# A change to a kernel

A Trainium2 kernel in raw Bass. Each change is traced through the code before it is run; then its result is given, and at the end why.

## The inputs

From the reference program:

~~~python
D_MODEL = 1024
BATCH = 1
SEQ = 512
DEPTH = 2
GROUP_WIDTH = 256
MIX_WIDTH = 4 * GROUP_WIDTH
NORM_EPS = 1e-6
SSM_HEADS = 4
SSM_HEAD_DIM = 64
SSM_GROUPS = 2
SSM_STATE = 64
SSM_CONV = 4
SSM_CHUNK = 128
SSM_XBC = SSM_HEADS * SSM_HEAD_DIM + 2 * SSM_GROUPS * SSM_STATE
SSM_IN = GROUP_WIDTH + SSM_XBC + SSM_HEADS
LRU_BLOCKS = 4
LRU_BLOCK_DIM = 64
LRU_CONV = 4
LRU_C = 8.0
LRU_IN = 2 * GROUP_WIDTH
RWKV_HEADS = 4
RWKV_HEAD_DIM = 64
RWKV_DECAY_LORA = 64
RWKV_ICLR_LORA = 64
RWKV_GATE_LORA = 128
RWKV_GN_EPS = 64e-5
RWKV_IN = 3 * GROUP_WIDTH + RWKV_DECAY_LORA + RWKV_ICLR_LORA + RWKV_GATE_LORA
NSA_HEADS = 4
NSA_HEAD_DIM = 64
NSA_CMP_STRIDE = 16
NSA_CMP_LEN = 2 * NSA_CMP_STRIDE
NSA_CMP_HIDDEN = 256
NSA_SEL_BLOCK = 64
NSA_SEL_TOPN = 16
NSA_WINDOW = 512
NSA_Q_BLOCK = 128
NSA_FORCE = 1e4
NSA_IN = NSA_HEADS * NSA_HEAD_DIM + 6 * NSA_HEAD_DIM + 3 * NSA_HEADS
N_IN = SSM_IN + LRU_IN + RWKV_IN + NSA_IN
PEER_HEADS = 8
PEER_NKEYS = 128
PEER_KEY_DIM = 128
~~~

The reference program's inputs, by name, type and shape:

~~~text
x: float32 [1, 512, 1024]
mix_norm: float32 [2, 1024]
w_in: float32 [2, 1024, 2960]
w_out: float32 [2, 1024, 1024]
ssm_conv_w: float32 [2, 4, 512]
ssm_conv_b: float32 [2, 512]
ssm_dt_bias: float32 [2, 4]
ssm_a_log: float32 [2, 4]
ssm_d: float32 [2, 4]
ssm_norm: float32 [2, 256]
lru_conv_w: float32 [2, 4, 256]
lru_conv_b: float32 [2, 256]
lru_wa: float32 [2, 4, 64, 64]
lru_ba: float32 [2, 4, 64]
lru_wi: float32 [2, 4, 64, 64]
lru_bi: float32 [2, 4, 64]
lru_lambda: float32 [2, 256]
rwkv_mu: float32 [2, 1024]
rwkv_w0: float32 [2, 256]
rwkv_w2: float32 [2, 64, 256]
rwkv_a0: float32 [2, 256]
rwkv_a2: float32 [2, 64, 256]
rwkv_g2: float32 [2, 128, 256]
rwkv_kk: float32 [2, 256]
rwkv_ka: float32 [2, 256]
rwkv_rk: float32 [2, 4, 64]
rwkv_ln_w: float32 [2, 256]
rwkv_ln_b: float32 [2, 256]
nsa_cmp_pos: float32 [2, 2, 32, 64]
nsa_cmp_w1: float32 [2, 2, 2048, 256]
nsa_cmp_w2: float32 [2, 2, 256, 64]
ffn_norm: float32 [2, 1024]
peer_wq: float32 [2, 1024, 2048]
peer_keys: float32 [2, 8, 2, 128, 128]
peer_u: float32 [2, 16384, 1024]
peer_v: float32 [2, 16384, 1024]
final_norm: float32 [1024]
~~~

## The kernel

This version passes the check below. Parts that the changes do not touch are left out, as marked.

~~~python
import math
from contextlib import ExitStack, contextmanager
import numpy as np
import concourse.bass as bass
from concourse import mybir
F32 = mybir.dt.float32
F32R = mybir.dt.float32r
U32 = mybir.dt.uint32
ALU = mybir.AluOpType
ACT = mybir.ActivationFunctionType
AX = mybir.AxisListType
P = 128
SEQ = 512
# ... lines 14 to 21 left out
T_SMALL, T_R, T_K, T_V, T_WDAD, T_GD = 10, 11, 13, 15, 17, 18
T_Q, T_CMP, T_KSKW, T_VSVW = 19, 21, 22, 23
N_COLS = 24
LEAD = 4
SLOTS = 4
VEC = {}
# ... lines 28 to 40 left out
def stage(nc, *names):
    with ExitStack() as held:
        sems = {n: held.enter_context(nc.semaphore(n)) for n in names}
        with nc.Block() as block:
            yield block, sems
        for s in sems.values():
            nc.sync.sem_clear(s)
        nc.all_engine_barrier()
# ... lines 49 to 55 left out
def make_constants(nc, k):
    with stage(nc, "const_done") as (block, s):
        @block.gpsimd
        def _(pool):
            step = in_order(pool, s["const_done"])
            step(nc.gpsimd.memset(k.ones[:, :], 1.0))
# ... lines 62 to 64 left out
            one = k.ones[:, :]
            keep(k.ident[:, :], one, [[-1, P]], 0, 1, ALU.is_equal)
# ... lines 67 to 78 left out
            step(nc.gpsimd.iota(k.iota128[:, :], pattern=[[1, P]], base=0, channel_multiplier=0,
                                allow_small_or_imprecise_dtypes=True))
            step(nc.gpsimd.memset(k.first_row[:, :], 0.0))
def load_layer_vectors(nc, k, A, l):
    with stage(nc, "vectors_in", "zeroed") as (block, s):
# ... lines 84 to 92 left out
def norm_and_transpose(nc, k, gain, hi, lo, weights, layer_tile, keys=None, late=None):
    with stage(nc, "weights_in", "squares", "variance", "deviation", "inverse", "scaled", "turned", "hi_done", "lo_done") as (block, s):
# ... lines 95 to 102 left out
        def _(act):
            for t in range(TT):
                if t:
                    act.wait_ge(s["squares"], t)
                nc.scalar.activation(k.wide[:, 0, :], k.h[:, t, :], ACT.Square,
# ... lines 108 to 110 left out
            for b in range(DB):
                act.wait_ge(s["turned"], b + 1)
                last = nc.scalar.activation(hi[:, b, :], k.bank[b][:, :], ACT.Copy, scale=k.vec[:, gain + b:gain + b + 1])
                if late is not None:
                    last = nc.scalar.activation(late[:, b, :], k.bank[b][:, SEQ - late.shape[2]:], ACT.Copy, scale=k.vec[:, gain + b:gain + b + 1])
# ... lines 116 to 131 left out
        def _(pe):
            pe.wait_ge(s["scaled"], TT)
            for b in range(DB):
# ... lines 135 to 137 left out
                last.then_inc(s["turned"], 1)
def three_products(nc, out, left, right, first, last):
    nc.tensor.matmul(out, left[0], right[0], start=first, stop=False)
    nc.tensor.matmul(out, left[0], right[1], start=False, stop=False)
    return nc.tensor.matmul(out, left[1], right[0], start=False, stop=last)
def project(nc, k, weights, layer_tile, n_tiles, out, lead, x_hi, x_lo, beside=None):
    per = SLOTS
    trips = n_tiles // per
    with ExitStack() as held:
        w_hi = held.enter_context(nc.sbuf_tensor(f"w_hi{n_tiles}", [P, 2, DM], F32R))
        w_lo = held.enter_context(nc.sbuf_tensor(f"w_lo{n_tiles}", [P, 2, DM], F32R))
        with stage(nc, "tile_done", "act_out", "dve_out", "hi_done", "lo_done", *[f"weights_in{u}" for u in range(per)],
# ... lines 150 to 243 left out
    for tile, which in ((T_GATE, cols), (T_SMALL, small), (T_R, rest)):
# ... lines 245 to 277 left out
def conv(nc, k, step, out, tile, weight, bias):
    src = k.cols[:, tile, :]
    step(nc.vector.tensor_scalar(out, src[:, LEAD - 3:LEAD - 3 + SEQ], k.vec[:, weight:weight + 1],
                                 k.vec[:, bias:bias + 1], ALU.mult, ALU.add))
# ... lines 282 to 296 left out
def ssd_mixer(nc, k, xbc, sz):
    H = SSD_HEADS
    with ExitStack() as held:
        def sb(name, shape):
            return held.enter_context(nc.sbuf_tensor(name, shape, F32))
# ... lines 302 to 315 left out
        with stage(nc, "dve_done",
                   "sums", "cs_out", "diffs", "exps", "row_exps", "turned", "xdt_ready", "c_ready", "gram",
                   "scores_ready", "state_sum", "state_ready", "y_sum", "gated", "squared", "norm_sum", "norm_var",
                   "norm_dev") as (block, s):
            @block.scalar
            def _(act):
# ... lines 322 to 326 left out
                nc.scalar.activation(to_end[:, :], to_end[:, :], ACT.Exp).then_inc(s["exps"], 1)
                act.wait_ge(s["diffs"], 2)
                nc.scalar.activation(decay, decay, ACT.Exp).then_inc(s["exps"], 1)
                for g in range(2):
                    act.wait_ge(s["gated"], g + 1)
                    nc.scalar.activation(k.xT[:, g, :], y[:, g, :], ACT.Square).then_inc(s["squared"], 1)
# ... lines 333 to 336 left out
            def _(dve):
                step = in_order(dve, s["dve_done"])
# ... lines 339 to 363 left out
                dve.wait_ge(s["turned"], 3)
# ... lines 365 to 371 left out
                dve.wait_ge(s["exps"], 1)
# ... lines 373 to 376 left out
                dve.wait_ge(s["exps"], 2)
# ... lines 378 to 413 left out
            def _(pe):
# ... lines 415 to 421 left out
                for i in range(3):
                    for t in range(TT):
                        last = nc.tensor.transpose(k.bank[5 + i][:, t * P:(t + 1) * P], xbc[:, i, t * P:(t + 1) * P], k.ident[:, :])
                    last.then_inc(s["turned"], 1)
# ... lines 426 to 449 left out
                for g in range(2):
                    pe.wait_ge(s["squared"], g + 1)
                    nc.tensor.matmul(k.bank[g][:, :], k.ones[:, :], k.xT[:, g, :], start=True, stop=True).then_inc(s["norm_sum"], 1)
class MixersBeside:
# ... lines 454 to 459 left out
    def __init__(self, nc, k, held, xbc, silu_z):
        def sb(name, shape):
            return held.enter_context(nc.sbuf_tensor(name, shape, F32))
# ... lines 463 to 487 left out
    def scalar(self, act, s, tile):
        nc, k = self.nc, self.k
        if tile == 9:
            act.wait_ge(s["lam_abs"], 1)
            nc.scalar.activation(self.l1[:, :], self.l4[:, :], ACT.Exp, scale=-1.0).then_inc(s["lam_exp"], 1)
        if tile in (12, 13):
            i = tile - 12
            act.wait_ge(s["gates_sum"], i + 1)
            for n, (dst, b) in enumerate(((self.rate, "lru_ba"), (self.gate_i, "lru_bi"))):
                nc.scalar.activation(dst[:, i, :], k.bank[self.BANK + 2 * i + n][:, :], ACT.Sigmoid,
                                     bias=k.vec[:, VEC[b] + i:VEC[b] + i + 1]).then_inc(s["sigmoids"], 1)
# ... lines 499 to 503 left out
        if tile == 17:
# ... lines 505 to 509 left out
            nc.scalar.activation(k.dt[:, :], self.t3[:, :], ACT.Exp, scale=-1.0).then_inc(s["dt_exp"], 1)
# ... lines 511 to 596 left out
def rwkv_prepare(nc, k, r):
# ... lines 598 to 601 left out
    shifted = k.cols[:, T_R:T_R + 8, LEAD - 1:LEAD - 1 + SEQ]
# ... lines 603 to 607 left out
    with stage(nc, "dve_done", "mixed_in", "padded", "lora_in", "lora_out", "gates", "kk_ready", "kk_sq", "kk_sum",
               "kk_var", "kk_dev", "scanned", "exps", "rk_ready", "rk_sum", "zeroed", "operands", "spread") as (block, s):
# ... lines 610 to 615 left out
        def _(act):
# ... lines 617 to 619 left out
            for i in range(2):
                act.wait_ge(s["lora_out"], 3 * i + 1)
                nc.scalar.activation(sig_w[:, i, :], k.bank[i][:, :], ACT.Sigmoid, bias=vec("w0", i)).then_inc(s["gates"], 1)
                act.wait_ge(s["lora_out"], 3 * i + 2)
                nc.scalar.activation(a[:, i, :], k.bank[2 + i][:, :], ACT.Sigmoid, bias=vec("a0", i)).then_inc(s["gates"], 1)
            act.wait_ge(s["mixed_in"], 1)
            for i in range(2):
                nc.scalar.activation(kk[:, i, :], mix[:, 2 + i, :], ACT.Copy, scale=vec("kk", i)).then_inc(s["kk_ready"], 1)
            act.wait_ge(s["kk_ready"], 2)
            nc.scalar.activation(tmp, kk, ACT.Square).then_inc(s["kk_sq"], 1)
# ... lines 630 to 633 left out
            nc.scalar.activation(pdec, total, ACT.Exp, scale=-DECAY).then_inc(s["exps"], 1)
            nc.scalar.activation(inv, total, ACT.Exp, scale=DECAY).then_inc(s["exps"], 1)
            nc.scalar.activation(prev, prev, ACT.Exp, scale=-DECAY).then_inc(s["exps"], 1)
# ... lines 637 to 639 left out
            for n, (pad, at, src) in enumerate(((r.b_pad, 0, r.beta), (r.a_pad, 0, r.alpha), (r.a_pad, 2, r.rho))):
                act.wait_ge(s["operands"], n + 1)
                for i in range(2):
                    for e in range(2):
                        q = slice(64 * e, 64 * e + 64)
                        nc.scalar.copy(pad[q, i, at + e, :], src[q, i, :]).then_inc(s["spread"], 1)
        @block.vector
        def _(dve):
            step = in_order(dve, s["dve_done"])
# ... lines 649 to 657 left out
            for tiles in (slice(6, 8), slice(0, 6)):
                step(nc.vector.tensor_tensor(diff[:, tiles, :], shifted[:, tiles, :], now[:, tiles, :], ALU.subtract))
# ... lines 660 to 685 left out
            dve.wait_ge(s["exps"], 3)
# ... lines 687 to 712 left out
def rwkv_chunks(nc, k, r):
# ... lines 714 to 726 left out
    with stage(nc, "masked", "zeroed", "turned", "product", "dve_kept", "act_kept", "pool_kept", "dve_done", "act_done") as (block, s):
# ... lines 728 to 732 left out
        def _(pe):
            mm = nc.tensor.matmul
            def turn(t):
# ... lines 736 to 740 left out
                last.then_inc(s["turned"], 1)
# ... lines 742 to 818 left out
        def _(dve):
            step = in_order(dve, s["dve_done"])
# ... lines 821 to 882 left out
        def _(act):
            step = in_order(act, s["act_done"])
            cp = nc.scalar.copy
            for t in range(TT):
                c = slice(t * P, (t + 1) * P)
                heads = lambda b, at: k.bank[b][:, at:at + 256].rearrange("p (h d) -> p h d", h=4)
                act.wait_ge(s["turned"], t + 1)
# ... lines 890 to 908 left out
                step(nc.scalar.activation(r.uT[:, :, :], four(0)[:, :, 0:64], ACT.Copy, scale=-1.0))
# ... lines 910 to 913 left out
        def _(pool):
            rows = k.same[32][:, :].rearrange("p (c w) -> p c w", w=CH)[:, :, 0]
            def spread(dst, src):
# ... lines 917 to 921 left out
            for t in range(TT):
                act_did(pool, "turn", t)
                spread(r.beta_c, r.betT)
                spread(r.v_c, r.vT).then_inc(s["pool_kept"], 1)
                act_did(pool, "u", t)
                spread(r.u_c, r.uT).then_inc(s["pool_kept"], 1)
def rwkv_carry(nc, k, r):
# ... lines 929 to 932 left out
    with stage(nc, "dve_done", "carried", "stepped", "y_done", "y_ready", "mean_sum", "dev_ready", "squares", "var_sum",
               "var_ready", "root") as (block, s):
        @block.vector
        def _(dve):
            step = in_order(dve, s["dve_done"])
# ... lines 938 to 983 left out
        def _(act):
            for i in range(2):
                act.wait_ge(s["dev_ready"], i + 1)
                nc.scalar.activation(sq[:, i, :], dev[:, i, :], ACT.Square).then_inc(s["squares"], 1)
            act.wait_ge(s["var_ready"], 2)
            nc.scalar.activation(sq, sq, ACT.Sqrt).then_inc(s["root"], 1)
def rwkv_mixer(nc, k):
    with ExitStack() as held:
        def sb(name, shape):
            return held.enter_context(nc.sbuf_tensor(name, shape, F32))
# ... lines 994 to 1002 left out
        with ExitStack() as first:
            r.lpad = first.enter_context(nc.sbuf_tensor("rw_lpad", [P, 2, SEQ], F32))
# ... lines 1005 to 1018 left out
def attention(nc, k, a):
# ... lines 1020 to 1025 left out
    S, X, PT = 3, 3, 2
    with stage(nc, "dve_done", "pool_done", "bias_ready", "moved", "keys_ready", "values_turned", "values_ready",
               "gate_ready", "scores", "read", "biased", "exps", "inverse", "scaled", "turned", "kept", "summed", "w1_in",
# ... lines 1029 to 1053 left out
        def _(dve):
            step = in_order(dve, s["dve_done"])
# ... lines 1056 to 1063 left out
            for u, (qt, h, br) in enumerate(units):
# ... lines 1065 to 1067 left out
                if u >= X:
                    dve.wait_ge(s["turned"], u - X + 1)
# ... lines 1070 to 1074 left out
                if u >= 1:
                    dve.wait_ge(s["exps"], u)
# ... lines 1077 to 1085 left out
            dve.wait_ge(s["exps"], n)
# ... lines 1087 to 1091 left out
        def _(act):
            nc.scalar.activation(a.gate[:, :, :], k.smallT[:, :, 4:16], ACT.Sigmoid).then_inc(s["gate_ready"], 1)
            for i in range(n + 2):
                if i < n:
                    act.wait_ge(s["biased"], i + 1)
                    w = a.weights[:, i % X, 0:width(i)]
                    nc.scalar.activation(w, w, ACT.Exp, bias=a.neg_max[:, i:i + 1],
                                         accum_out=a.total[:, i:i + 1]).then_inc(s["exps"], 1)
                u = i - 2
                if u >= 0:
                    act.wait_ge(s["turned"], u + 1)
                    if u >= PT:
                        act.wait_ge(s["summed"], u - PT + 1)
                    nc.scalar.copy(a.turned[:, u % PT, 0:width(u)], k.bank[3 + u % PT][:, 0:width(u)]).then_inc(s["kept"], 1)
        @block.tensor
        def _(pe):
# ... lines 1108 to 1113 left out
            for i in range(n + 3):
# ... lines 1115 to 1129 left out
                if 0 <= u < n:
                    pe.wait_ge(s["scaled"], u + 1)
                    if u >= PT:
                        pe.wait_ge(s["kept"], u - PT + 1)
# ... lines 1134 to 1136 left out
                    last.then_inc(s["turned"], 1)
                u = i - 3
                if u >= 0:
                    qt, h, br = units[u]
                    pe.wait_ge(s["kept"], u + 1)
                    o = k.bank[5 + h // 2][64 * (h % 2):64 * (h % 2) + 64, qt * P:(qt + 1) * P]
                    for b in range(qt + 1):
                        last = nc.tensor.matmul(o, a.vT[:, b, br * 64:(br + 1) * 64], a.turned[:, u % PT, b * P:(b + 1) * P],
                                                start=(br == 0 and b == 0), stop=(br == 1 and b == qt))
                    last.then_inc(s["summed"], 1)
def compressed_attention(nc, k, a, w_out):
    H = 4
    with ExitStack() as held:
        def sb(name, shape):
            return held.enter_context(nc.sbuf_tensor(name, shape, F32))
# ... lines 1152 to 1162 left out
        with stage(nc, "dve_done", "dist_ready", "hidden_ready", "kv_sum", "kv_ready",
                   "scores", "shifted", "exps", "weights_ready", "turned", "kept", "summed", "rows_in") as (block, s):
# ... lines 1165 to 1174 left out
            def _(dve):
                step = in_order(dve, s["dve_done"])
# ... lines 1177 to 1195 left out
                nc.vector.tensor_tensor(flat, flat, mx[:, :].unsqueeze(2).to_broadcast([P, TT * H, NBLK]), ALU.subtract).then_inc(s["shifted"], 1)
                dve.wait_ge(s["exps"], 1)
# ... lines 1198 to 1204 left out
                dve.wait_ge(s["turned"], 1)
                nc.vector.tensor_copy(wT[:, :, :], k.bank[5][:, :].rearrange("p (t q) -> p t q", t=TT)).then_inc(s["kept"], 1)
# ... lines 1207 to 1210 left out
            def _(act):
# ... lines 1212 to 1214 left out
                act.wait_ge(s["shifted"], 1)
                nc.scalar.activation(flat, flat, ACT.Exp).then_inc(s["exps"], 1)
            @block.tensor
            def _(pe):
# ... lines 1219 to 1235 left out
                last.then_inc(s["turned"], 1)
                pe.wait_ge(s["kept"], 1)
# ... lines 1238 to 1242 left out
def nsa_mixer(nc, k, A, l):
    with ExitStack() as held:
        def sb(name, shape):
            return held.enter_context(nc.sbuf_tensor(name, shape, F32))
# ... lines 1247 to 1253 left out
        with ExitStack() as first:
            fb = lambda name, shape: first.enter_context(nc.sbuf_tensor(name, shape, F32))
# ... lines 1256 to 1260 left out
            a.turned = fb("nsa_turned", [P, 2, SEQ])
# ... lines 1262 to 1266 left out
def output_projection(nc, k, A, l):
    with ExitStack() as held:
        def sb(name, shape):
            return held.enter_context(nc.sbuf_tensor(name, shape, F32R))
        w_hi, w_lo = sb("out_w_hi", [P, 2, DM]), sb("out_w_lo", [P, 2, DM])
        m_hi, m_lo = sb("out_m_hi", [P, 2, SEQ]), sb("out_m_lo", [P, 2, SEQ])
        with stage(nc, "block_done", "hi_done", "lo_done", "added", "weights_in0", "weights_in1", "weights_in2", "weights_in3") as (block, s):
            loaded = (s["weights_in0"], s["weights_in1"], s["weights_in2"], s["weights_in3"])
            @block.sync
            def _(sp):
                for c in range(SLOTS):
                    sp.sem_inc(loaded[c], 16)
                for c in range(SLOTS, DB):
                    sp.wait_ge(s["lo_done"], c - SLOTS + 1)
                    sp.dma_start(k.ring[:, c % SLOTS, :], A["w_out"][bass.ds(l, 1), c, :, :].rearrange("a p c -> (a p) c")).then_inc(loaded[c % SLOTS], 16)
            @block.scalar
            def _(act):
                for c in range(DB):
                    act.wait_ge(loaded[c % SLOTS], 16 * (c // SLOTS + 1))
                    if c >= 2:
                        act.wait_ge(s["block_done"], c - 1)
                    nc.scalar.copy(m_hi[:, c % 2, :], k.mixed[:, c, :])
                    nc.scalar.copy(w_hi[:, c % 2, :], k.ring[:, c % SLOTS, :]).then_inc(s["hi_done"], 1)
            @block.tensor
            def _(pe):
                for c in range(DB):
                    pe.wait_ge(s["lo_done"], c + 1)
                    for t in range(TT):
                        for half in range(2):
                            token, o = slice(t * P, (t + 1) * P), slice(half * 512, (half + 1) * 512)
                            last = three_products(nc, k.bank[2 * t + half][:, :], (m_hi[:, c % 2, token], m_lo[:, c % 2, token]),
                                                  (w_hi[:, c % 2, o], w_lo[:, c % 2, o]), c == 0, c == DB - 1)
                    last.then_inc(s["block_done"], 1)
            @block.vector
            def _(dve):
                for c in range(DB):
                    dve.wait_ge(s["hi_done"], c + 1)
                    nc.vector.tensor_tensor(m_lo[:, c % 2, :], k.mixed[:, c, :], m_hi[:, c % 2, :].bitcast(F32), ALU.subtract)
                    nc.vector.tensor_tensor(w_lo[:, c % 2, :], k.ring[:, c % SLOTS, :], w_hi[:, c % 2, :].bitcast(F32),
                                            ALU.subtract).then_inc(s["lo_done"], 1)
                dve.wait_ge(s["block_done"], DB)
                for t in range(TT):
                    for half in range(2):
                        o = slice(half * 512, (half + 1) * 512)
                        nc.vector.tensor_tensor(k.h[:, t, o], k.h[:, t, o], k.bank[2 * t + half][:, :], ALU.add).then_inc(s["added"], 1)
HEADS = 8
TOP = 16
PICKS = HEADS * TOP
ORDER = (0, 2, 3, 1)
SPARSE = 2
DENSE = (TT - SPARSE) * P
STEPS = SPARSE * PICKS
ROW_SLOTS = 7
LAG = 4
BATCH = 2
TILES = P
ACTS = 22
OWN_ACTS = 14
RUN_AHEAD = 20
GELU_LAG = 2
U_RING = 4
V_RING = 4
QUADS = DENSE // 4
HOTS = 8
GROUP = 16
GROUPS = DENSE // GROUP
READ = 8
CHOOSE_AT = {2: 0, 3: 14, 1: 84}
PIECES = 14
EXPS_AT = {2: 6, 3: 20, 1: 90}
TURN_AT = {2: 15, 3: 30}
KEEP_AT = {2: 16, 3: 31}
QUADS_AT = 16
# ... lines 1340 to 1348 stand in the diff
def u_until(beat):
    if beat <= TILES_AT:
        return max(0, min(RUN_AHEAD, (beat + 1) // 3))
    return min(TILES, RUN_AHEAD + beat - TILES_AT)
def gated_until(beat):
    return 0 if beat <= TILES_AT else min(TILES, beat - TILES_AT + 2)
def now(until, beat):
    return range(until(beat), until(beat + 1))
def counted(engine, done):
    count = [0]
    def mark(instruction):
        count[0] += 1
        return instruction.then_inc(done, 1)
    def settle():
        engine.wait_ge(done, count[0])
    return mark, settle
def query_and_rank(nc, k, p, A, l, x_hi, x_lo, w_hi, w_lo):
    tiles = 2 * HEADS
    with stage(nc, "tile_done", "q_out", "scores", "ranked", "dve_done", "hi_done", "lo_done", "gain_in", "x_ready",
               *[f"weights_in{u}" for u in range(SLOTS)]) as (block, s):
        loaded = [s[f"weights_in{u}"] for u in range(SLOTS)]
        @block.sync
        def _(sp):
            sp.dma_start(p.gain[:, :], A["ffn_row"][bass.ds(l, 1), :].to_broadcast([P, DM])).then_inc(s["gain_in"], 16)
            for n in range(SLOTS, tiles):
                sp.wait_ge(s["lo_done"], n - SLOTS + 1)
                sp.dma_start(k.ring[:, n % SLOTS, :], A["peer_wq"][bass.ds(l * tiles + n, 1), :, :]
                             .rearrange("a p c -> (a p) c")).then_inc(loaded[n % SLOTS], 16)
        @block.scalar
        def _(act):
            def high(n):
                if n >= SLOTS:
                    act.wait_ge(loaded[n % SLOTS], 16 * (n // SLOTS))
                nc.scalar.copy(w_hi[:, n % 2, :], k.ring[:, n % SLOTS, :]).then_inc(s["hi_done"], 1)
            high(0)
            high(1)
            for n in range(tiles):
                act.wait_ge(s["tile_done"], n + 1)
                if n + 2 < tiles:
                    high(n + 2)
                if n >= 2:
                    act.wait_ge(s["scores"], n - 1)
                nc.scalar.copy(p.q[:, n % 2, :], k.bank[n % 4][:, :]).then_inc(s["q_out"], 1)
        @block.gpsimd
        def _(pool):
            for n in range(tiles):
                pool.wait_ge(s["hi_done"], n + 1)
                nc.gpsimd.tensor_tensor(w_lo[:, n % 2, :], k.ring[:, n % SLOTS, :], w_hi[:, n % 2, :].bitcast(F32),
                                        ALU.subtract).then_inc(s["lo_done"], 1)
            pool.wait_ge(s["gain_in"], 16)
            for t in range(SPARSE):
                nc.gpsimd.tensor_tensor(k.wide[:, t, :], k.wide[:, t, :], p.gain[:, :], ALU.mult).then_inc(s["x_ready"], 1)
            pool.wait_ge(s["x_ready"], SPARSE)
        @block.tensor
        def _(pe):
            def score(n):
                pe.wait_ge(s["q_out"], n + 1)
                if n >= 4:
                    pe.wait_ge(s["ranked"], n - 3)
                for t in range(TT):
                    last = nc.tensor.matmul(k.bank[4 + n % 4][:, t * P:(t + 1) * P], p.q[:, n % 2, t * P:(t + 1) * P],
                                            p.keys[:, n * P:(n + 1) * P], start=True, stop=True)
                last.then_inc(s["scores"], 1)
            for n in range(tiles):
                pe.wait_ge(s["lo_done"], n + 1)
                if n >= 4:
                    pe.wait_ge(s["q_out"], n - 3)
                for b in range(DB):
                    c = slice(b * P, (b + 1) * P)
                    last = three_products(nc, k.bank[n % 4][:, :], (w_hi[:, n % 2, c], w_lo[:, n % 2, c]),
                                          (x_hi[:, b, :], x_lo[:, b, :]), b == 0, b == DB - 1)
                last.then_inc(s["tile_done"], 1)
# ... lines 1421 to 1424 left out
        def _(dve):
            mark, settle = counted(dve, s["dve_done"])
# ... lines 1427 to 1438 left out
                    mark(nc.vector.max(out=p.best[:, t, n, 8:16], in_=p.rest[:, t, 0:P]))
                settle()
                for t in range(TT):
                    last = nc.vector.max_index(out=p.index[:, t, n, 8:16], in_max=p.best[:, t, n, 8:16], in_values=p.rest[:, t, 0:P])
                last.then_inc(s["ranked"], 1)
            dve.wait_ge(s["ranked"], tiles)
def choose_chunk(nc, k, p, s, dve, mark, settle, t):
    nth = ORDER.index(t)
    sparse = t < SPARSE
    best = p.best[:, t, :, :].rearrange("p (h c) k -> p h c k", c=2)
    chosen = p.chosen
    gate = (p.gate[:, t, :] if sparse else p.chosen[:, 2, :]).rearrange("p (h k) -> p h k", k=TOP)
    mark(nc.vector.tensor_tensor(p.sums[:, :, :, :], best[:, :, 0, :].unsqueeze(3).to_broadcast([P, HEADS, TOP, TOP]),
                                 best[:, :, 1, :].unsqueeze(2).to_broadcast([P, HEADS, TOP, TOP]), ALU.add))
    settle()
    yield
    rest = p.rest[:, :, :].rearrange("p n w -> p (n w)").rearrange("p (n w) -> p n w", n=2)
    for first in range(0, HEADS, 2):
        heads = range(first, first + 2)
        values = {h: p.sums[:, h, :, :].rearrange("p a b -> p (a b)") for h in heads}
        for h in heads:
            mark(nc.vector.max(out=p.top[:, h, 0:8], in_=values[h]))
        settle()
        for h in heads:
            nc.vector.max_index(out=p.where[:, h, 0:8], in_max=p.top[:, h, 0:8], in_values=values[h])
            mark(nc.vector.match_replace(out=rest[:, h % 2, :], in_to_replace=p.top[:, h, 0:8], in_values=values[h], imm_value=-3.0e38))
        settle()
        for h in heads:
            mark(nc.vector.max(out=p.top[:, h, 8:16], in_=rest[:, h % 2, :]))
        settle()
        for h in heads:
            mark(nc.vector.max_index(out=p.where[:, h, 8:16], in_max=p.top[:, h, 8:16], in_values=rest[:, h % 2, :]))
        settle()
        yield
    if nth >= 2:
        dve.wait_ge(s["turned"], nth - 1)
    nc.vector.tensor_tensor(gate, p.top[:, :, :], p.top[:, :, 0:1].to_broadcast([P, HEADS, TOP]), ALU.subtract).then_inc(s["shifted"], 1)
    flat = p.where[:, :, :].rearrange("p h k -> p (h k)")
    mark(nc.vector.tensor_scalar(p.rank[:, 0, :], flat, 4, None, ALU.logical_shift_right))
    mark(nc.vector.tensor_scalar(p.rank[:, 1, :], flat, 15, None, ALU.bitwise_and))
    mark(nc.vector.tensor_copy(p.index_f[:, :, :], p.index[:, t, :, :]))
    settle()
    mark(nc.vector.tensor_copy(p.rank_f[:, :, :], p.rank[:, :, :]))
    settle()
    yield
    index = p.index_f[:, :, :].rearrange("p (h c) k -> p h c k", c=2)
    hot = p.sums[:, :, :, :].rearrange("p h k a -> p (h k) a")
    for c in range(2):
        mark(nc.vector.tensor_tensor(hot, p.rank_f[:, c, :].unsqueeze(2).to_broadcast([P, P, TOP]),
                                     k.iota16[:, :].unsqueeze(1).to_broadcast([P, P, TOP]), ALU.is_equal))
        settle()
        yield
        mark(nc.vector.tensor_tensor(p.sums[:, :, :, :], p.sums[:, :, :, :],
                                     index[:, :, c, :].unsqueeze(2).to_broadcast([P, HEADS, TOP, TOP]), ALU.mult))
        settle()
        yield
        mark(nc.vector.tensor_reduce(out=chosen[:, c, :], in_=hot, axis=AX.X, op=ALU.add))
        settle()
        yield
    if sparse:
        mark(nc.vector.tensor_scalar(chosen[:, 1, :], chosen[:, 1, :], k.first_row[:, 0:1], None, ALU.add))
        settle()
        nc.vector.scalar_tensor_tensor(out=p.rows[:, t, :], in0=chosen[:, 0, :], scalar=float(P), in1=chosen[:, 1, :],
                                       op0=ALU.mult, op1=ALU.add).then_inc(s["indexed"], 1)
        dve.wait_ge(s["indexed"], t + 1)
    yield
    dve.wait_ge(s["exps"], nth + 1)
    mark(nc.vector.tensor_reduce(out=p.total[:, :], in_=gate, axis=AX.X, op=ALU.add))
    settle()
    mark(nc.vector.reciprocal(p.total[:, :], p.total[:, :]))
    settle()
    nc.vector.tensor_tensor(gate, gate, p.total[:, :].unsqueeze(2).to_broadcast([P, HEADS, TOP]), ALU.mult).then_inc(s["chosen"], 1)
# ... lines 1511 to 1517 stand in the diff
        u_in = [s[f"u_in{n}"] for n in range(U_RING)]
        v_in = [s[f"v_in{n}"] for n in range(V_RING)]
        g_in, stored = (s["g_in0"], s["g_in1"]), (s["stored0"], s["stored1"])
        u_raw = k.xT[:, :, :].rearrange("p b t -> p (b t)").rearrange("p (n c) -> p n c", n=U_RING)
        spread = p.staging[:, :].rearrange("p (g j t) -> p g j t", g=2, j=P)
        near = p.staging[:, :].rearrange("p (e g j t) -> p e g j t", e=2, g=GROUPS, j=READ)
        own_acts = p.acts_u[:, :].rearrange("p (n t) -> p n t", t=DENSE)
        more_acts = k.wide[:, SPARSE:TT, :].rearrange("p a c -> p (a c)").rearrange("p (n t) -> p n t", t=DENSE)
        def act_of(j):
            at = j % ACTS
            return own_acts[:, at, :] if at < OWN_ACTS else more_acts[:, at - OWN_ACTS, :]
        bank_of, bank_before = {}, {}
        for j in range(TILES):
            bank_of[j] = j % 2 if j < RUN_AHEAD else j % 4
            bank_before[j] = max([i for i in range(j) if bank_of[i] == bank_of[j]], default=None)
        @block.sync
        def _(sp):
            def load_u(j):
                if j >= U_RING:
                    sp.wait_ge(s["u_done"], j - U_RING + 1)
                sp.dma_start(u_raw[:, j % U_RING, :], A["peer_ut"][bass.ds(l * TILES + j, 1), :, :]
                             .rearrange("a p c -> (a p) c")).then_inc(u_in[j % U_RING], 16)
            def load_v(j):
                if j >= V_RING:
                    sp.wait_ge(s["v_done"], j - V_RING + 1)
                sp.dma_start(k.ring[:, j % V_RING, :], A["peer_uv"][bass.ds((l * TILES + j) * P, P), DM:2 * DM]).then_inc(v_in[j % V_RING], 16)
            def load_gates(c):
                if c >= 2:
                    sp.wait_ge(s["gated"], READ * (c - 1))
                sp.dma_start(near[:, c % 2, :, :, :].rearrange("p g j t -> p (g j t)"),
                             p.gates[:, c:c + 1, :, :].rearrange("p a g n -> p (a g n)")).then_inc(g_in[c % 2], 16)
            for j in range(RUN_AHEAD + U_RING - 1):
                load_u(j)
                if 0 <= j - (RUN_AHEAD - V_RING) < V_RING:
                    load_v(j - (RUN_AHEAD - V_RING))
            for g in range(2):
                sp.wait_ge(stored[g], 16 * (GROUPS // 2))
            load_gates(0)
            for j in range(TILES):
                if j % READ == 0 and j // READ + 1 < TILES // READ:
                    load_gates(j // READ + 1)
                if RUN_AHEAD + U_RING - 1 + j < TILES:
                    load_u(RUN_AHEAD + U_RING - 1 + j)
                if j and V_RING + j - 1 < TILES:
                    load_v(V_RING + j - 1)
        @block.gpsimd
        def _(pool):
            def gather(n):
                t, pick = n // PICKS, n % PICKS
                if pick == 0:
                    pool.wait_ge(s["indexed"], t + 1)
                if n >= ROW_SLOTS:
                    pool.wait_ge(s["summed"], n - ROW_SLOTS + 1)
# ... lines 1571 to 1590 stand in the diff
            for n in range(ROW_SLOTS):
                pool.wait_ge(row_in[n], 16 * len(range(n, STEPS, ROW_SLOTS)))
        @block.tensor
        def _(pe):
            def turn(t):
                pe.wait_ge(s["chosen"], ORDER.index(t) + 1)
                if t > SPARSE:
                    pe.wait_ge(s["kept"], t - SPARSE)
                for n in range(3):
                    last = nc.tensor.transpose(k.bank[4][:, n * P:(n + 1) * P], p.chosen[:, n, :], k.ident[:, :])
# ... lines 1601 to 1606 stand in the diff
                for n in range(4):
                    at = 4 * (q % 2) + n
                    last = nc.tensor.matmul(k.bank[2 + q % 2][:, n * P:(n + 1) * P], p.hot2[:, at, :], p.hot1[:, at, :],
                                            start=True, stop=True)
                last.then_inc(s["spread"], 1)
            def with_u(j):
                pe.wait_ge(u_in[j % U_RING], 16 * (j // U_RING + 1))
                if bank_before[j] is not None:
                    pe.wait_ge(s["gelus_u"], bank_before[j] + 1)
                elif bank_of[j] >= 2:
                    pe.wait_ge(s["copied"], QUADS)
                for b in range(DB):
                    last = nc.tensor.matmul(k.bank[bank_of[j]][:, 0:DENSE], u_raw[:, j % U_RING, b * P:(b + 1) * P], p.x_late[:, b, :],
                                            start=b == 0, stop=b == DB - 1)
                last.then_inc(s["u_done"], 1)
            def with_v(j):
                pe.wait_ge(v_in[j % V_RING], 16 * (j // V_RING + 1))
                pe.wait_ge(s["gated"], j + 1)
                if j == 0:
                    pe.wait_ge(s["kept"], 2)
                for t in range(2):
                    for half in range(2):
                        last = nc.tensor.matmul(k.bank[4 + 2 * t + half][:, :], act_of(j)[:, t * P:(t + 1) * P],
                                                k.ring[:, j % V_RING, half * 512:(half + 1) * 512], start=j == 0, stop=j == TILES - 1)
                last.then_inc(s["v_done"], 1)
            for beat in range(BEATS):
                for t in TURN_AT:
                    if beat == TURN_AT[t]:
                        turn(t)
                if 0 <= beat - QUADS_AT < QUADS:
                    spread_quad(beat - QUADS_AT)
                for j in now(u_until, beat):
                    with_u(j)
                if beat >= TILES_AT:
                    with_v(beat - TILES_AT)
        @block.scalar
        def _(act):
            def exps(t):
                gate = p.gate[:, t, :] if t < SPARSE else p.chosen[:, 2, :]
                act.wait_ge(s["shifted"], ORDER.index(t) + 1)
                nc.scalar.activation(gate, gate, ACT.Exp).then_inc(s["exps"], 1)
            def keep(t):
# ... lines 1649 to 1654 stand in the diff
                nc.scalar.activation(p.coef[:, t, at:at + BATCH], p.dots[:, t, at:at + BATCH], ACT.Gelu_apprx_tanh).then_inc(s["gelus"], 1)
            def gelu_u(j):
                act.wait_ge(s["u_done"], j + 1)
# ... lines 1658 to 1663 stand in the diff
                if q % 4 == 0 and g >= 2:
                    act.wait_ge(stored[g % 2], 16 * (g // 2))
                at = 4 * (q % 4)
                nc.scalar.copy(spread[:, g % 2, :, at:at + 4].rearrange("p j t -> p t j"),
                               k.bank[2 + q % 2][:, :].rearrange("p (t j) -> p t j", t=4)).then_inc(s["copied"], 1)
                if q % 4 == 3:
                    act.wait_ge(s["copied"], q + 1)
                    act.dma_start(p.gates[:, :, g:g + 1, :].rearrange("p c a n -> p c (a n)"),
                                  spread[:, g % 2, :, :].rearrange("p (c j) t -> p c (j t)", j=READ)).then_inc(stored[g % 2], 16)
            exps(0)
            for beat in range(BEATS):
                for t in KEEP_AT:
                    if beat == EXPS_AT[t]:
                        exps(t)
                    if beat == KEEP_AT[t]:
                        keep(t)
                if beat == EXPS_AT[1]:
                    exps(1)
# ... lines 1682 to 1687 stand in the diff
                    gelu_u(j)
        @block.vector
        def _(dve):
            mark, settle = counted(dve, s["dve_done"])
            def first_hots(q):
                if q % (QUADS // 2) == 0:
# ... lines 1694 to 1700 stand in the diff
            def dot(n):
                t, pick = n // PICKS, n % PICKS
                dve.wait_ge(row_in[n % ROW_SLOTS], 16 * (n // ROW_SLOTS + 1))
                u = p.slots[:, n % ROW_SLOTS, 0:DM]
                nc.vector.tensor_tensor_reduce(out=u, in0=u, in1=k.wide[:, t, :], scale=1.0, scalar=0.0, op0=ALU.mult,
                                               op1=ALU.add, accum_out=p.dots[:, t, pick:pick + 1]).then_inc(s["dots"], 1)
            def add_row(m):
                t, pick = m // PICKS, m % PICKS
                if m % BATCH == 0:
                    c = slice(pick, pick + BATCH)
                    dve.wait_ge(s["gelus"], m // BATCH + 1)
                    nc.vector.tensor_tensor(p.coef[:, t, c], p.coef[:, t, c], p.gate[:, t, c], ALU.mult).then_inc(s["coefs"], 1)
                    dve.wait_ge(s["coefs"], m // BATCH + 1)
                if m:
                    dve.wait_ge(s["summed"], m)
                nc.vector.scalar_tensor_tensor(out=k.h[:, t, :], in0=p.slots[:, m % ROW_SLOTS, DM:2 * DM], scalar=p.coef[:, t, pick:pick + 1],
                                               in1=k.h[:, t, :], op0=ALU.mult, op1=ALU.add).then_inc(s["summed"], 1)
            def gate_tile(j):
                dve.wait_ge(s["gelus_u"], j + 1)
                c = j // READ
                dve.wait_ge(g_in[c % 2], 16 * (c // 2 + 1))
                mine = act_of(j).rearrange("p (g t) -> p g t", t=GROUP)
                nc.vector.tensor_tensor(mine, mine, near[:, c % 2, :, j % READ, :], ALU.mult).then_inc(s["gated"], 1)
            for _ in choose_chunk(nc, k, p, s, dve, mark, settle, 0):
                pass
            choosing = {t: choose_chunk(nc, k, p, s, dve, mark, settle, t) for t in CHOOSE_AT}
            for beat in range(BEATS):
                for t in CHOOSE_AT:
                    if 0 <= beat - CHOOSE_AT[t] < PIECES:
                        next(choosing[t])
                if 0 <= beat - QUADS_AT < QUADS:
                    first_hots(beat - QUADS_AT)
                for n in now(steps_until, beat):
                    dot(n)
                    if n >= LAG:
                        add_row(n - LAG)
                for j in now(gated_until, beat):
                    gate_tile(j)
            for m in range(STEPS - LAG, STEPS):
                add_row(m)
            dve.wait_ge(s["v_done"], TILES)
            for o in range(4):
                t, half = SPARSE + o // 2, slice(o % 2 * 512, (o % 2 + 1) * 512)
                nc.vector.tensor_tensor(k.h[:, t, half], k.h[:, t, half], k.bank[4 + o][:, :], ALU.add).then_inc(s["y_added"], 1)
            nc.vector.tensor_scalar(k.first_row[:, :], k.first_row[:, :], float(P * P), None, ALU.add).then_inc(s["y_added"], 1)
            dve.wait_ge(s["y_added"], 5)
            dve.wait_ge(s["summed"], STEPS)
    nc.gpsimd.dma_reset()
    for sem in k.row_in:
        nc.gpsimd.sem_clear(sem)
    nc.all_engine_barrier()
def peer(nc, k, A, l, gates):
    with ExitStack() as held:
        def sb(name, shape, dt=F32):
            return held.enter_context(nc.sbuf_tensor(name, shape, dt))
        p = Named()
        p.gates = gates
        p.best = sb("peer_best", [P, TT, 2 * HEADS, TOP])
        p.index = sb("peer_index", [P, TT, 2 * HEADS, TOP], U32)
        p.x_late = sb("peer_x_late", [P, DB, DENSE])
        p.rest = sb("peer_rest", [P, 4, P])
        with ExitStack() as first:
            def fb(name, shape, dt=F32):
                return first.enter_context(nc.sbuf_tensor(name, shape, dt))
            p.keys = fb("peer_keys", [P, 2 * HEADS * P])
            p.q = fb("peer_q", [P, 2, SEQ])
            p.gain = fb("peer_gain", [P, DM])
            x_hi, x_lo = fb("ffn_x_hi", [P, DB, SEQ], F32R), fb("ffn_x_lo", [P, DB, SEQ], F32R)
            w_hi, w_lo = fb("peer_w_hi", [P, 2, DM], F32R), fb("peer_w_lo", [P, 2, DM], F32R)
            norm_and_transpose(nc, k, VEC["ffn_norm"], x_hi, x_lo, A["peer_wq"], l * 16,
                               (p.keys[:, :], A["peer_keys"][bass.ds(l, 1), :, :].rearrange("a p c -> (a p) c")), p.x_late)
            query_and_rank(nc, k, p, A, l, x_hi, x_lo, w_hi, w_lo)
# ... lines 1773 to 1778 left out
        p.chosen = sb("peer_chosen", [P, 3, P])
        p.total = sb("peer_total", [P, HEADS])
        p.rows = sb("peer_rows", [P, SPARSE, PICKS], U32)
        p.gate = sb("peer_gate", [P, SPARSE, PICKS])
        p.dots = sb("peer_dots", [P, SPARSE, PICKS])
        p.coef = sb("peer_coef", [P, SPARSE, PICKS])
        p.picks = sb("peer_picks", [P, 3, DENSE])
        p.hot1 = sb("peer_hot1", [P, HOTS, P])
        p.hot2 = sb("peer_hot2", [P, HOTS, P])
# ... lines 1788 to 1791 left out
def final_norm(nc, k, A, out):
    with stage(nc, "gain_in", "squares", "variance", "deviation", "dve_done", "normed", "stored") as (block, s):
# ... lines 1794 to 1801 left out
        def _(act):
            for t in range(TT):
                if t:
                    act.wait_ge(s["squares"], t)
                nc.scalar.activation(k.xT[:, 2:4, :].rearrange("p a c -> p (a c)"), k.h[:, t, :], ACT.Square,
# ... lines 1807 to 1810 left out
        def _(dve):
            step = in_order(dve, s["dve_done"])
# ... lines 1813 to 1821 left out
def program(nc, A, out):
    ctx = ExitStack()
    with ctx:
        def sb(name, shape, dt=F32):
            return ctx.enter_context(nc.sbuf_tensor(name, shape, dt))
# ... lines 1827 to 1839 left out
        k.ones = sb("ones", [P, P])
# ... lines 1841 to 1846 left out
        k.iota128 = sb("iota128", [P, P])
# ... lines 1848 to 1852 left out
        with stage(nc, "x_in") as (block, s):
# ... lines 1854 to 1857 left out
        with nc.Fori(0, DEPTH) as l:
            with ExitStack() as held:
                k.cols = held.enter_context(nc.sbuf_tensor("cols", [P, N_COLS, LEAD + SEQ], F32))
# ... lines 1861 to 1886 left out
~~~

## The check

Each version is built for the chip and then run in the instruction-level simulator with its race detector on. The run must end, and the outputs must be finite and agree with the reference within bounds. A version can fail by a data race, a semaphore race, a deadlock, NaN or inf, wrong values, a read of memory that it has not written, or a refusal by the build. The simulator fills memory that was never written with NaN and refuses most reads of bytes that still belong to an earlier tile. The race detector takes semaphore waits and drains, with what follows from them, as order. Queue order serves between TensorE's matmuls and transposes, except in the row-tile case below; on another engine it does not order a compute instruction's write after an earlier compute instruction's read, whatever the distance. It also counts as data races, when nothing orders them, two engines on one PSUM bank and 32-partition quadrant, reads included; two matmuls from different row tiles of one tiling mode into one bank and quadrant; and two Pool instructions in which different Q7 cores both read or both write the same 16 partitions, the cores being counted from each operand's start partition. A wait on an engine's compute instruction covers its earlier compute instructions. Most reads of SBUF or PSUM bytes last written under another tensor's name are refused, padding included.

## Change 1, to the kernel above

~~~diff
--- before.py
+++ after.py
@@ -1340,9 +1340,10 @@
 TILES_AT = 84
 BEATS = TILES_AT + TILES
 def steps_until(beat):
+    chosen = CHOOSE_AT[3] + PIECES
     if beat <= TILES_AT - 4:
-        return max(beat, 0) // 3
-    first = (TILES_AT - 4) // 3 + 4
+        return max(beat, 0) // 3 + max(beat - chosen, 0) // 3
+    first = (TILES_AT - 4) // 3 + (TILES_AT - 4 - chosen) // 3 + 4
     if beat <= TILES_AT:
         return first + beat - TILES_AT
     return first + (min(beat, BEATS) - TILES_AT) * (STEPS - first) // TILES
@@ -1511,7 +1512,7 @@
     dve.wait_ge(s["chosen"], nth + 1)
     yield
 def experts(nc, k, p, A, l):
-    with stage(nc, "dve_done", "shifted", "exps", "indexed", "chosen", "turned", "kept", "hot1", "hot2", "spread", "copied",
+    with stage(nc, "dve_done", "shifted", "exps", "indexed", "chosen", "turned", "kept", "hot1", "hot1_pool", "squared", "hot2", "spread", "copied",
                "stored0", "stored1", "u_done", "gelus_u", "gated", "v_done", "dots", "gelus", "coefs", "summed", "y_added",
                "g_in0", "g_in1", *[f"u_in{n}" for n in range(U_RING)], *[f"v_in{n}" for n in range(V_RING)]) as (block, s):
         row_in = k.row_in
@@ -1571,20 +1572,20 @@
                 nc.gpsimd.indirect_dma_start(out=p.slots[:, n % ROW_SLOTS, :], out_offset=None, in_=A["peer_uv"],
                                              in_offset=bass.IndirectOffsetOnAxis(ap=p.rows[:, t, pick:pick + 1], axis=0),
                                              ).then_inc(row_in[n % ROW_SLOTS], 16)
-            def second_hots(q):
+            def first_hots(q):
                 if q % (QUADS // 2) == 0:
                     pool.wait_ge(s["kept"], q // (QUADS // 2) + 1)
                 if q >= 2:
                     pool.wait_ge(s["spread"], q - 1)
-                for n in range(4):
-                    last = nc.gpsimd.tensor_scalar(p.hot2[:, 4 * (q % 2) + n, :], k.iota128[:, :], p.picks[:, 1, 4 * q + n:4 * q + n + 1],
-                                                   None, ALU.is_equal)
-                last.then_inc(s["hot2"], 1)
+                for n in range(2, 4):
+                    last = nc.gpsimd.tensor_scalar(p.hot1[:, 4 * (q % 2) + n, :], k.iota128[:, :], p.picks[:, 0, 4 * q + n:4 * q + n + 1],
+                                                   p.picks[:, 2, 4 * q + n:4 * q + n + 1], ALU.is_equal, ALU.mult)
+                last.then_inc(s["hot1_pool"], 1)
             for n in range(ROW_SLOTS):
                 gather(n)
             for beat in range(BEATS):
                 if 0 <= beat - QUADS_AT < QUADS:
-                    second_hots(beat - QUADS_AT)
+                    first_hots(beat - QUADS_AT)
                 for n in now(steps_until, beat):
                     if n >= LAG and n - LAG + ROW_SLOTS < STEPS:
                         gather(n - LAG + ROW_SLOTS)
@@ -1601,6 +1602,7 @@
                 last.then_inc(s["turned"], 1)
             def spread_quad(q):
                 pe.wait_ge(s["hot1"], q + 1)
+                pe.wait_ge(s["hot1_pool"], q + 1)
                 pe.wait_ge(s["hot2"], q + 1)
                 if q >= 2:
                     pe.wait_ge(s["copied"], q - 1)
@@ -1649,6 +1651,7 @@
                 act.wait_ge(s["turned"], t - SPARSE + 1)
                 nc.scalar.copy(p.picks[:, :, (t - SPARSE) * P:(t - SPARSE + 1) * P],
                                k.bank[4][:, 0:3 * P].rearrange("p (n t) -> p n t", n=3)).then_inc(s["kept"], 1)
+                act.wait_ge(s["kept"], t - SPARSE + 1)
             def gelu_step(g):
                 t, at = g * BATCH // PICKS, g * BATCH % PICKS
                 act.wait_ge(s["dots"], (g + 1) * BATCH)
@@ -1658,6 +1661,16 @@
                 if j >= ACTS:
                     act.wait_ge(s["v_done"], j - ACTS + 1)
                 nc.scalar.activation(act_of(j), k.bank[bank_of[j]][:, 0:DENSE], ACT.Gelu_apprx_tanh).then_inc(s["gelus_u"], 1)
+            def second_hots(q):
+                hot = p.hot2[:, 4 * (q % 2):4 * (q % 2) + 4, :]
+                if q >= 2:
+                    act.wait_ge(s["spread"], q - 1)
+                for n in range(4):
+                    last = nc.scalar.activation(hot[:, n, :], k.iota128[:, :], ACT.Square, scale=-1.0,
+                                                bias=p.picks[:, 1, 4 * q + n:4 * q + n + 1])
+                last.then_inc(s["squared"], 1)
+                act.wait_ge(s["squared"], q + 1)
+                nc.scalar.activation(hot, hot, ACT.Relu, scale=-1.0, bias=k.ones[:, 0:1]).then_inc(s["hot2"], 1)
             def copy_quad(q):
                 g = q // 4
                 act.wait_ge(s["spread"], q + 1)
@@ -1682,6 +1695,8 @@
                 for n in now(steps_until, beat):
                     if n % BATCH == BATCH - 1:
                         gelu_step(n // BATCH)
+                if 0 <= beat - QUADS_AT < QUADS:
+                    second_hots(beat - QUADS_AT)
                 if 0 <= beat - 1 - QUADS_AT < QUADS:
                     copy_quad(beat - 1 - QUADS_AT)
                 for j in now(u_until, beat - GELU_LAG):
@@ -1694,7 +1709,7 @@
                     dve.wait_ge(s["kept"], q // (QUADS // 2) + 1)
                 if q >= 2:
                     dve.wait_ge(s["spread"], q - 1)
-                for n in range(4):
+                for n in range(2):
                     last = nc.vector.tensor_scalar(p.hot1[:, 4 * (q % 2) + n, :], k.iota128[:, :], p.picks[:, 0, 4 * q + n:4 * q + n + 1],
                                                    p.picks[:, 2, 4 * q + n:4 * q + n + 1], ALU.is_equal, ALU.mult)
                 last.then_inc(s["hot1"], 1)
~~~

### Trace

1. Hunks in order.
- `steps_until`: extra term `max(beat - chosen, 0) // 3`, `chosen` = 14 + 14 = 28, and a new `first`. It moves gathers, dots, row additions and gelu steps on Pool, DVE and ACT.
- `stage`: new semaphores `hot1_pool` and `squared`.
- Pool: `second_hots` (writes `p.hot2`) becomes `first_hots`, writing slots n = 2, 3 of each `p.hot1` half and incrementing `hot1_pool`.
- PE `spread_quad`: extra wait on `hot1_pool`.
- ACT `keep`: own wait on `kept`.
- ACT: new `second_hots` writes `p.hot2` through Square and Relu, with `squared` and `hot2`.
- ACT beat loop: calls it after the gelu steps and before `copy_quad`.
- DVE `first_hots`: `range(4)` becomes `range(2)`.

2. Schedule arithmetic. At beat 28 the value is 9 + 0. At 31 it is 10 + 1 = 11, and at 33 it is 11 + 1 = 12. At 80 it is 26 + 52//3 = 43. `first` = 26 + 17 + 4 = 47, so 81 gives 44 and 84 gives 47, with no jump or drop. At 212 it gives 47 + 128·209//128 = 256 = `STEPS`. The first term rises at multiples of 3 and the second at beats congruent to 1 modulo 3, so at most one step falls in a beat before 84. After 84 the rate is 209/128, at most two. Every engine calls the same function, so each n occurs once on each.

3. Can steps outrun data? Steps from 128 use t = 1. `gather(128)` is issued at step 125, near beat 84 + 78·128/209, about 131. It waits `indexed` 2, which chunk 1 delivers in beats 84 to 97. Steps in 0..127 use `p.rows` and `p.gate` of t = 0, finished before the beat loop. The earlier steps therefore read ready data.

4. Slot ring. At step n Pool issues `gather(n + 3)`, which waits `summed` ≥ n − 3, meaning `add_row(n - 4)` is done. DVE does that in its own step n. `add_row(n - 4)` needs the gelu step of pair (n − 4)//2, issued by ACT at step at most n − 3, after `dot` of that step. All references go to the same or an earlier step. The slot is reused only after its previous row was summed, as before.

5. Is there a cycle through the new hot work? Take q = 30, beat 46. ACT first does any gelu step of beat 46, needing DVE's dot of beat 46. DVE before that dot runs `first_hots(30)`, waiting `spread` ≥ 29, which is quad 28 on PE beat 44. Quad 28 waits `hot1`, `hot1_pool` and `hot2` ≥ 29, given in beat 44 of DVE, Pool and ACT, and `copied` ≥ 27, which is `copy_quad(26)` on ACT beat 43. ACT beat 44's own gelu step needs DVE beat 44, which needs quad 26. The chain only descends. Pool's beat 46 likewise waits quad 28.

6. First and last trips. q = 0, beat 16: ACT runs `keep(2)` first, as `KEEP_AT[2]` is 16, waiting `turned` 1 from PE beat 15. DVE and Pool wait `kept` ≥ 1. `second_hots(0)` needs no `spread`. PE gets all three counts at 1. q = 32, beat 48: `kept` 2 came from ACT beat 31, whose `turned` 2 needs PE beat 30 and `chosen` 3 from DVE beat 27. q = 63, beat 79: `copy_quad(63)` follows on ACT beat 80, and on PE `copied` 64 is first wanted by `with_u(22)` at beat 86.

7. Tile pipeline on ACT. For j ≥ 20, `gelu_u(j)` runs at beat j + 66 and needs `with_u` at j + 64, and `v_done` of tile j − 22, which PE issues at beat j + 62. That `with_v` waits `gated`, from DVE beat j + 60. These are all earlier beats, so changed step placement makes no cycle.

8. `hot1` shared by two writers. DVE writes 4·(q%2) + {0, 1} and Pool 4·(q%2) + {2, 3}; the bytes are disjoint and together cover the four slots PE reads. Before overwriting half q%2 both wait `spread` ≥ q − 1, so quad q − 2 has finished its reads. PE waits both semaphores, each incremented on the last instruction, whose completion covers the earlier one. The Pool operands are SBUF with two `[P, 1]` F32 scalars, all starting at partition 0, so no core touches another's partitions. Pool reads `picks` rows 0 and 2 after `kept`; `keep(3)` writes columns 128 to 255 while early quads read 0 to 127.

9. `picks` on ACT. The Square bias reads `p.picks[:, 1, ...]`, written by ACT's own `nc.scalar.copy`. The Trainium skill's VectorE page reports a stale read of a just-produced statistic used as a ScalarE scale, so queue order alone would not serve. The added `act.wait_ge(s["kept"], t - SPARSE + 1)` settles it: 1 for columns 0 to 127, 2 before q = 32.

10. `hot2` on ACT. Four Squares write `hot[:, n, :]`, the fourth increments `squared`, and ACT waits q + 1 before Relu reads and rewrites all four. Square at q = 2 over half 0 waits `spread` ≥ 1; quad 0 waited `hot2` ≥ 1, which is Relu of q = 0. So write after read by PE and by Relu, and write after write, are all ordered through that chain. PE waits `hot2` ≥ q + 1, incremented by Relu, not by the Squares.

11. Values. ACT computes func(scale·in + bias): (pick − iota)², then relu(1 − that). The second pick row is `chosen[:, 1, :]` for t = 2, 3; the `first_row` addition is under `if sparse`, so values are 0 to 127. Squares are integers up to 16129, exact in fp32. Equality gives relu(1) = 1; any other gives relu of 0 or less, 0. This equals the removed `is_equal`. The hot tensors are F32 by `sb`'s default.

12. Operands. `k.iota128` serves as a `[P, P]` input, matching `hot[:, n, :]`. `k.ones[:, 0:1]` is set to 1.0 in `make_constants` and used as all-ones later; the printed lines never rewrite it. Relu runs on `[P, 4, 128]` with a `[P, 1]` bias, in SBUF. Square with a bias pointer and Relu are ordinary ACTIVATE forms. No new buffer is allocated.

13. Semaphores. `squared` and `hot1_pool` end at 64, both waited at 64, and are cleared by `stage` after the block. `squared` in the SSD stage is released with that stage. No remaining wait refers to a Pool increment of `hot2`.

14. Weighing. No fault was found. The riskiest access is the in-place `hot2` chain on ACT, closed by `act.wait_ge(s["squared"], q + 1)` together with `act.wait_ge(s["spread"], q - 1)`; next is the bias read of `picks`, closed by the new `kept` wait. Residual doubt lies in the two-scalar Pool form and lines left out. The forecast is that the version passes.

Verdict before the run: it passes the check (chance of passing: 90 in 100).

### Result

The version passed the check. It also gave the right result on a Trainium2 chip.

## Why change 1 passed

A near version failed with a data race:

~~~text
RaceCondition: Single-core race (core 0)
READ(peer_picks) without proper synchronization with prior op WRITE(peer_picks) which is Activation instruction #301, but this READ is only synchronized with Activation instructions through #297.
Prior Instruction I-11707 : ACT TensorCopy wait:S[turned]>=1 out=[dt.float32@peer_picks_set:[[768, 128], [256, 3], [1, 128]]] in=[dt.float32@bank4_set:[[512, 128], [1, 384]]]  update:S[kept]++1
Current Instruction I-11708 : ACT Activation out=[dt.float32@peer_hot2_set:[[1024, 128], [1, 128]]] in=[dt.float32@iota128_set:[[128, 128], [1, 128]], dt.float32@peer_picks_set+256:[[768, 128], [1, 1]], -1, 0] func=ActivationFunctionType.Square 
~~~

From that version to this one:

~~~diff
--- before.py
+++ after.py
@@ -1652,4 +1652,5 @@
                 nc.scalar.copy(p.picks[:, :, (t - SPARSE) * P:(t - SPARSE + 1) * P],
                                k.bank[4][:, 0:3 * P].rearrange("p (n t) -> p n t", n=3)).then_inc(s["kept"], 1)
+                act.wait_ge(s["kept"], t - SPARSE + 1)
             def gelu_step(g):
                 t, at = g * BATCH // PICKS, g * BATCH % PICKS
~~~

The riskiest place is the move of `second_hots` onto the Activation queue. There `nc.scalar.activation(hot[:, n, :], k.iota128[:, :], ACT.Square, ... bias=p.picks[:, 1, ...])` reads what `keep` has just written on the same engine. At beat 16 both run back to back: `keep(2)`, then `second_hots(0)`.

The near version differs only by the missing `act.wait_ge(s["kept"], t - SPARSE + 1)`. Its message names the pair: the copy I-11707, which updates `kept`, and the Square I-11708, whose bias is `peer_picks_set+256`, row 1, column 0, so quad 0. The read was synchronized only through Activation instruction #297, and the copy is #301. The rule comes from the check's text, and the message and the Trainium skill's VectorE page bear it out: TensorE's matmuls and transposes apart, a same-engine read after write needs a semaphore wait or an explicit drain. With the line, `kept` ≥ 1 covers columns 0 to 127, and `kept` ≥ 2 at beat 31 covers the rest before quad 32 at beat 48.

The in-place step is held by `act.wait_ge(s["squared"], q + 1)` before Relu. Reuse of a half is held by `act.wait_ge(s["spread"], q - 1)`, since that quad had waited for the earlier Relu's `hot2`. In `hot1`, DVE and Pool write separate slots, and PE waits for both. Removing any of these other waits is not run.

The trace in hindsight. The forecast was right. Step 9 decided it, with steps 8 and 10 closing the other shared buffers. Step 7 is false in two places. "gated, from DVE beat j + 60" fails for j = 22 and 23: tiles 0 and 1 are gated at beat 84, because `gated_until(84)` is 0 and `gated_until(85)` is 3. `with_v(0)` and its gating share beat 84, which is still before `gelu_u(22)`, so "These are all earlier beats" holds. The need for `v_done` of tile j − 22 fails for j = 20 and 21: there is no such wait, since `ACTS` is 22. The conclusion stands, as `gelu_u(22)` comes at beat 88. The result settles the doubt over the two-scalar Pool form, and the chip run shows that the Square and Relu selection gives the right result there.

To carry over. When work moves onto the engine that produces its operand, TensorE's matmuls and transposes apart, check that this engine itself has a wait that covers the producing instruction, or an explicit drain, before the read, including for a `[P, 1]` bias, and between the two passes of an in-place rewrite.
